# A change to a kernel

A Trainium2 kernel in Tile. Each change is traced through the code before it is run; then its result is given, and at the end why.

## The inputs

From the reference program:

~~~python
D_MODEL = 1024
BATCH = 1
SEQ = 1024
DEPTH = 2
GRID_W = 64
NA_HEAD_DIM = 64
NA_WIDTH = D_MODEL // 2
NA_HEADS = NA_WIDTH // NA_HEAD_DIM
NA_WIN_R = 8
NA_WIN_C = 16
HY_WIDTH = D_MODEL // 2
HY_SHORT = 3
HY_EMB = 33
HY_FFN = 64
HY_TARGET = 1e-2
HY_FAST_PCT = 0.3
HY_SLOW_PCT = 1.5
SG_WIDTH = D_MODEL // 2
SG_GROUPS = 8
SG_CHUNK = 128
CV_WIDTH = D_MODEL // 2
CV_KERNEL = 31
MLP_HIDDEN = 4 * D_MODEL
N_EVEN = (DEPTH + 1) // 2
N_ODD = DEPTH // 2
EPS = 1e-6
kernel_name = 'hybrid_natten_hyena_gmlp_conformer_encoder'
_first_inputs = setup_inputs
_narrow_inputs = setup_inputs
~~~

The reference program's inputs, by name, type and shape:

~~~text
x: float32 [1, 1024, 1024]
norm_g: float32 [2, 2, 1024]
ev_w_in: float32 [1, 1024, 3072]
ev_rpb: float32 [1, 8, 15, 31]
hy_conv_w: float32 [1, 3, 1536]
hy_conv_b: float32 [1, 1536]
hy_w1: float32 [1, 33, 64]
hy_b1: float32 [1, 64]
hy_w2: float32 [1, 64, 64]
hy_b2: float32 [1, 64]
hy_w3: float32 [1, 64, 64]
hy_b3: float32 [1, 64]
hy_freq: float32 [1, 64]
hy_w_out: float32 [1, 64, 1024]
hy_skip: float32 [1, 512]
ev_w_out: float32 [1, 1024, 1024]
od_w_in: float32 [1, 1024, 2048]
sg_ln_g: float32 [1, 512]
sg_ln_b: float32 [1, 512]
sg_w: float32 [1, 8, 128, 128]
sg_b: float32 [1, 8, 128]
cv_dw_w: float32 [1, 31, 512]
cv_dw_b: float32 [1, 512]
cv_ln_g: float32 [1, 512]
cv_ln_b: float32 [1, 512]
od_w_out: float32 [1, 1024, 1024]
mlp_w1: float32 [2, 1024, 4096]
mlp_w2: float32 [2, 4096, 1024]
final_g: float32 [1024]
~~~

## The kernel

This version passes the check below. Parts that the changes do not touch are left out, as marked.

~~~python
import math
from itertools import chain
from contextlib import ExitStack
import numpy as np
import concourse.bass as bass
import concourse.tile as tile
from concourse import mybir
F32 = mybir.dt.float32
F32R = mybir.dt.float32r
AF = mybir.ActivationFunctionType
ALU = mybir.AluOpType
AX = mybir.AxisListType
PSUM = bass.MemoryType.PSUM
P = 128
D = 1024
T = 1024
HB = 512
EPS = 1e-6
MASKED = -1e30
SIDE_TAPS = (12, 12, 12, 15)
LEAD = 11
CONV_SPAN = 175
NORM_LEAD = 2
SGU_SIDE = (1, 4)
RING = 2
TAP_SPAN = (34.0, 38.0, 38.0, 38.0)
MULT_ENG = lambda nc: nc.vector
GATE_ENG = lambda nc: nc.vector
V_NG = 0
V_FG = 32
V_CW = 40
V_CB = 76
V_SKIP = 88
V_DW = 92
V_DB = 216
V_CG = 220
V_CLB = 224
V_SB = 228
V_FB = 236
NV = 240
class Builder:
    def __init__(self, ctx, tc, A, out):
        self.tc, self.nc, self.A, self.out = tc, tc.nc, A, out
        nc = self.nc
        pool = lambda name, bufs, **k: ctx.enter_context(tc.tile_pool(name=name, bufs=bufs, **k))
        self.const = pool("const", 1)
        self.sm = pool("sm", 4)
        self.wr = pool("wr", 2)
        self.wp = pool("wp", 2)
        self.pp = pool("parts", 16)
        self.ar = pool("ar", 15)
        self.ps = pool("ps", 8, space=PSUM)
        self.dr = pool("dr", 1, space=bass.MemoryType.DRAM)
        self.vec = self.const.tile([P, NV], F32, name="vec")
        nc.sync.dma_start(out=self.vec, in_=A["vec"])
        self.ident = self.const.tile([P, P], F32, name="ident")
        nc.sync.dma_start(out=self.ident, in_=A["ident"])
        self.ones = self.const.tile([P, P], F32, name="ones")
        nc.vector.memset(self.ones, 1.0)
        self.zeros = self.const.tile([P, P], F32, name="zeros")
        nc.vector.memset(self.zeros, 0.0)
        self.panels = []
        self.pending = None
        self.tails, self.early = [], []
        self.wp2 = None
        self.limit, self.split_eng = 1 << 30, nc.gpsimd
        self.x0d = [self.dr.tile([P, 1024], F32, name=f"x0d{c}") for c in range(4)]
        self.w2d = [self.dr.tile([P, 1024], F32, name=f"w2d{c}") for c in range(4)]
        self.attd = [self.dr.tile([P, 1024], F32, name=f"attd{c}") for c in range(4)]
        self.ud = self.dr.tile([4, P, 2, HB], F32, name="ud")
        self.bd = [[self.dr.tile([P, 1024], F32, name=f"bd{k}{q}") for q in range(4)] for k in range(2)]
        self.hspec = [[self.dr.tile([P, 1024], F32, name=f"hs{k}{q}") for q in range(4)] for k in range(2)]
        self.raw, self.split, self.used = {}, {}, 0
        self.extra = -1
    def tx(self, dt=F32):
        return self.xp.tile([P, 1024], dt, name="tx", tag="tx")
    def tp(self):
        return self.pp.tile([P, 1024], F32R, name="tp", tag="tp")
    def t4(self, dt=F32):
        return self.ar.tile([P, 1024], dt, name="t4", tag="t4")
    def t2(self, dt=F32):
        return self.k2.tile([P, HB], dt, name="t2", tag="t2")
    def bank(self):
        return self.ps.tile([P, HB], F32, name="bank", tag="bank")
    def v(self, col, p=slice(0, P)):
        return self.vec[p, col:col + 1]
    def hi_lo(self, src, hi, lo, eng=None):
        self.nc.scalar.copy(out=hi, in_=src)
        (eng or self.nc.vector).tensor_tensor(out=lo, in0=src, in1=hi.bitcast(F32), op=ALU.subtract)
    def split4(self, src, tile=None):
        tile = tile or (lambda: self.t4(F32R))
        hi, lo = tile(), tile()
        self.hi_lo(src, hi, lo)
        return hi, lo
    def load_parts(self, src, raw, tile):
        t = raw()
        self.nc.sync.dma_start(out=t, in_=src)
        return self.split4(t, tile)
    def _load(self, i):
        if i < min(len(self.panels), self.limit) and i not in self.raw:
            r = self.wr.tile([P, 1024], F32, name="wraw", tag="wraw")
            self.nc.sync.dma_start(out=r, in_=self.panels[i])
            self.raw[i] = r
    def _split(self, i):
        if i < min(len(self.panels), self.limit) and i not in self.split:
            self._load(i)
            if i == self.extra:
                hi, lo = self.tp(), self.tp()
            else:
                pool = self.wp2 if self.wp2 is not None and i % 3 == 2 else self.wp
                hi = pool.tile([P, 1024], F32R, name="whi", tag="whi")
                lo = pool.tile([P, 1024], F32R, name="wlo", tag="wlo")
            self.hi_lo(self.raw.pop(i), hi, lo, self.split_eng)
            self.raw[i] = None
            self.split[i] = (hi, lo)
    def panel(self, ahead=1):
        i = self.used
        self.used += 1
        for k in range(i, i + 1 + ahead):
            self._split(k)
        self._load(i + 1 + ahead)
        return self.split.pop(i) if i in self.split else None
    def mm3(self, out, lhs, rhs, start, stop):
        (lh, ll), (rh, rl) = lhs, rhs
        mm = self.nc.tensor.matmul
        mm(out=out, lhsT=lh, rhs=rh, start=start, stop=False)
        mm(out=out, lhsT=lh, rhs=rl, start=False, stop=False)
        mm(out=out, lhsT=ll, rhs=rh, start=False, stop=stop)
    def inv_sqrt(self, var, n):
        nc = self.nc
        s = self.sm.tile([P, 8], F32, name="is_s", tag="is_s")
        r = self.sm.tile([P, 8], F32, name="is_r", tag="is_r")
        t = self.sm.tile([P, 8], F32, name="is_t", tag="is_t")
# ... lines 134 to 139 left out
        o = self.sm.tile([P, 8], F32, name="is_o", tag="is_o")
        nc.vector.tensor_tensor(out=o[:, :n], in0=r[:, :n], in1=t[:, :n], op=ALU.mult)
        return o
    def token_sums(self, acc, b=None, start=True, stop=True, n=8):
        b = self.bank() if b is None else b
        for j in range(n):
            self.nc.tensor.matmul(out=b[:, j:j + 1], lhsT=acc[:, j * P:(j + 1) * P], rhs=self.ones[:, 0:1],
                                  start=start and j == 0, stop=stop and j == n - 1)
        return b
    def spread_half(self, c):
        b = self.bank()
        for j in range(c.shape[1]):
            self.nc.tensor.matmul(out=b[:, j * P:(j + 1) * P], lhsT=c[:, j:j + 1].broadcast_to([P, P]),
                                  rhs=self.ident, start=True, stop=True)
        return b
    def spread(self, c, o=None):
        o = self.t4() if o is None else o
        for h in range(2):
            self.nc.scalar.copy(out=o[:, h * HB:(h + 1) * HB], in_=self.spread_half(c[:, 4 * h:4 * h + 4]))
        return o
    def rstd(self, acc, n, got):
        b = self.token_sums(acc)
        var = self.sm.tile([P, 8], F32, name="var", tag="var")
        self.nc.vector.tensor_scalar(out=var, in0=b[:, 0:8], scalar1=1.0 / n, scalar2=EPS,
                                     op0=ALU.mult, op1=ALU.add)
        got.append(self.inv_sqrt(var, 8))
        yield
        got.append(self.spread(got[0]))
        yield
    def first_panels(self, xg, acc):
        got = []
        steps = self.rstd(acc, D, got)
        def parts():
            yield xg[:2]
            next(steps)
            yield xg[:5]
            next(steps)
            yield xg
        self.two_panels(parts())
        return got
    def add_square(self, acc, x, first):
        nc = self.nc
        if first:
            nc.scalar.activation(out=acc, in_=x, func=AF.Square)
        else:
            s = self.t4()
            nc.scalar.activation(out=s, in_=x, func=AF.Square)
            nc.vector.tensor_tensor(out=acc, in0=acc, in1=s, op=ALU.add)
    def scaled_parts(self, x, gcol):
        hi, lo = self.tp(), self.tp()
        self.nc.scalar.activation(out=hi, in_=x, func=AF.Identity, scale=self.v(gcol))
        self.nc.vector.scalar_tensor_tensor(out=lo, in0=x, scalar=self.v(gcol), in1=hi.bitcast(F32),
                                            op0=ALU.mult, op1=ALU.subtract)
        return hi, lo
    def scaled_input(self):
        nc = self.nc
        xg, acc = [], self.t4()
# ... lines 197 to 207 left out
        var = self.sm.tile([P, 8], F32, name="var", tag="var")
        nc.vector.tensor_scalar(out=var, in0=b[:, 0:8], scalar1=1.0 / D, scalar2=EPS, op0=ALU.mult, op1=ALU.add)
        self.rb = self.rbp.tile([P, 1024], F32, name="rb")
# ... lines 211 to 252 left out
        res = []
# ... lines 254 to 266 left out
    def dft(self, terms, kc, evac):
        b = self.bank()
        n = 2 * len(terms)
        i = 0
        for pan, cs, x in terms:
            for rc in range(2):
                s = slice(cs * HB + rc * 256 + kc * P, cs * HB + rc * 256 + (kc + 1) * P)
                self.mm3(b, (pan[0][:, s], pan[1][:, s]),
                         (x[0][:, rc * HB:(rc + 1) * HB], x[1][:, rc * HB:(rc + 1) * HB]),
                         i == 0, i == n - 1)
                i += 1
        evac(b)
    def filters(self, st):
# ... lines 280 to 282 left out
        first = [True]
        def squares(h):
            s = self.t4()
            nc.scalar.activation(out=s, in_=h, func=AF.Square)
            if first[0]:
                nc.gpsimd.tensor_tensor(out=ss, in0=s[:, :HB], in1=s[:, HB:], op=ALU.add)
                first[0] = False
            else:
                for i in range(2):
                    nc.gpsimd.tensor_tensor(out=ss, in0=ss, in1=s[:, i * HB:(i + 1) * HB], op=ALU.add)
        re, im = slice(0, HB), slice(HB, 1024)
        b = {}
        for q in (0, 2, 1, 3):
# ... lines 296 to 306 left out
            for kc in range(2):
# ... lines 308 to 319 left out
                else:
                    def onto(x, op, flip=False):
                        return lambda k: nc.vector.tensor_tensor(out=x, in0=k if flip else x, in1=x if flip else k, op=op)
                    self.dft([(pan, 0, gp)], kc, onto(b[1, kc][:, re], ALU.add))
# ... lines 324 to 333 left out
        var = self.sm.tile([P, 8], F32, name="var", tag="var")
        nc.vector.tensor_copy(out=var[:, :4], in_=k[:, :4])
        sc = self.inv_sqrt(var[:, :4], 4)
        self.fscale = self.const.tile([P, 4], F32, name="fscale")
        nc.vector.tensor_copy(out=self.fscale, in_=sc[:, :4])
    def filter_spectrum(self):
        for kc in range(2):
            b = []
            for q in range(4):
                t = self.tx()
                self.nc.sync.dma_start(out=t, in_=self.bd[kc][q])
                b.append(t)
            for k, t in enumerate(self.butterfly(b, [self.nc.gpsimd, self.nc.vector], -1, self.tx())):
                self.nc.sync.dma_start(out=self.hspec[kc][k], in_=t)
                yield 1.0
    def butterfly(self, x, eng, sign, n):
        e = lambda i: eng[i % len(eng)]
        e(0).tensor_tensor(out=n, in0=x[0], in1=x[2], op=ALU.subtract)
        e(1).tensor_tensor(out=x[0], in0=x[0], in1=x[2], op=ALU.add)
        e(0).tensor_tensor(out=x[2], in0=x[1], in1=x[3], op=ALU.subtract)
        e(1).tensor_tensor(out=x[1], in0=x[1], in1=x[3], op=ALU.add)
        return self.second_half([x[0], x[1]], [n, x[2]], x[3], eng, sign)
    def second_half(self, s, d, n, eng, sign):
        e = lambda i: eng[i % len(eng)]
        re, im = slice(0, HB), slice(HB, 1024)
        e(0).tensor_tensor(out=n, in0=s[0], in1=s[1], op=ALU.add)
        e(1).tensor_tensor(out=s[0], in0=s[0], in1=s[1], op=ALU.subtract)
        m, p = s[1], d[0]
        e(0).tensor_tensor(out=m[:, re], in0=d[0][:, re], in1=d[1][:, im], op=ALU.add)
        e(1).tensor_tensor(out=m[:, im], in0=d[0][:, im], in1=d[1][:, re], op=ALU.subtract)
        e(0).tensor_tensor(out=p[:, re], in0=d[0][:, re], in1=d[1][:, im], op=ALU.subtract)
        e(1).tensor_tensor(out=p[:, im], in0=d[0][:, im], in1=d[1][:, re], op=ALU.add)
        return [n, m, s[0], p] if sign < 0 else [n, p, s[0], m]
    def project(self, pan, act, evac, chunks=range(8)):
        for _ in self.project_steps(pan, act, evac, chunks):
            pass
    def project_steps(self, pan, act, evac, chunks=range(8)):
        chunks = list(chunks)
        bs = [self.bank(), self.bank()]
        for n, c in enumerate(chunks):
            for h in range(2):
                hs = slice(h * HB, (h + 1) * HB)
                s = slice(n * P, (n + 1) * P)
                self.mm3(bs[h], (pan[0][:, s], pan[1][:, s]), (act[c][0][:, hs], act[c][1][:, hs]),
                         n == 0, n == len(chunks) - 1)
            if n == 4:
                while self.tails:
                    self.tails.pop(0)()
            yield 1.3
        for h in range(2):
            evac(bs[h], slice(h * HB, (h + 1) * HB))
    def two_panels(self, xg_steps, each=None):
        pans = [self.panel(1), self.panel(0)]
        banks = [[self.bank(), self.bank()] for _ in pans]
        c = 0
        for n, xg in enumerate(xg_steps):
# ... lines 390 to 399 left out
    def first_products(self):
        hid, got = self.filter_hidden(), {}
        def steps():
            for xg in self.scaled_input():
                got["xg"] = xg
                yield xg
        def each(n):
            if n in (1, 3, 5, 7):
                got["st"] = next(hid)
        self.two_panels(steps(), each)
        return got["xg"], got["st"]
    def panel_product(self, xg, evac):
        if self.early:
            for h, b in enumerate(self.early.pop(0)):
                evac(b, slice(h * HB, (h + 1) * HB))
        else:
            yield from self.project_steps(self.panel(), xg, evac)
    def hyena_in(self, c, xg):
        nc, rb = self.nc, self.rb
        ys = {}
        for part in (1, 2, 0):
            p = self.t4()
            def evac(b, hs):
                nc.vector.tensor_tensor(out=p[:, hs], in0=b, in1=rb[:, hs], op=ALU.mult)
            yield from self.panel_product(xg, evac)
            y = self.t4()
            k = 4 * part + c
            w = [self.v(V_CW + 12 * j + k) for j in range(3)]
            nc.vector.tensor_scalar(out=y, in0=p, scalar1=w[1], scalar2=self.v(V_CB + k),
                                    op0=ALU.mult, op1=ALU.add)
            nc.vector.scalar_tensor_tensor(out=y[:, 1:], in0=p[:, :T - 1], scalar=w[0], in1=y[:, 1:],
                                           op0=ALU.mult, op1=ALU.add)
            nc.vector.scalar_tensor_tensor(out=y[:, :T - 1], in0=p[:, 1:], scalar=w[2], in1=y[:, :T - 1],
                                           op0=ALU.mult, op1=ALU.add)
            ys[part] = y
            if part == 2:
                u = ys[1]
                nc.gpsimd.tensor_tensor(out=u, in0=ys[2], in1=ys[1], op=ALU.mult)
        def tail():
            uv = u.rearrange("p (r q) -> p q r", q=4)
            for rc in range(2):
                b = self.bank()
                for q in range(4):
                    nc.tensor.transpose(out=b[:, q * P:(q + 1) * P],
                                        in_=uv[:, q, rc * P:(rc + 1) * P], identity=self.ident)
                t = self.t2()
                nc.scalar.copy(out=t, in_=b)
                nc.sync.dma_start(
                    out=self.ud[:, :, rc, c * P:(c + 1) * P].rearrange("q r c -> r q c"),
                    in_=t.rearrange("r (q c) -> r q c", q=4))
            nc.sync.dma_start(out=self.x0d[c], in_=ys[0])
            w2 = self.t4()
            nc.vector.scalar_tensor_tensor(out=w2, in0=u, scalar=self.v(V_SKIP + c), in1=ys[0],
                                           op0=ALU.mult, op1=ALU.mult)
            nc.sync.dma_start(out=self.w2d[c], in_=w2)
        self.tails.append(tail)
    def qkv(self, i, xg, res):
        nc, rb = self.nc, self.rb
        q, k, v = self.t4(), self.t4(), self.t4()
        yield from self.project_steps(self.panel(), xg, lambda b, hs: nc.vector.scalar_tensor_tensor(
            out=q[:, hs], in0=b, scalar=0.125, in1=rb[:, hs], op0=ALU.mult, op1=ALU.mult))
        yield from self.project_steps(self.panel(), xg, lambda b, hs: nc.vector.tensor_tensor(
            out=k[:, hs], in0=b, in1=rb[:, hs], op=ALU.mult))
        qk = [self.queries_keys(hb, q, k) for hb in range(2)]
        yield from self.project_steps(self.panel(), xg, lambda b, hs: nc.vector.tensor_tensor(
            out=v[:, hs], in0=b, in1=rb[:, hs], op=ALU.mult))
        yield 0.5
        vs = self.values(v)
        res[i] = [(qk[hb], vs[hb]) for hb in range(2)]
        yield 0.5
    def queries_keys(self, hb, q, k):
        nc = self.nc
        a, z = slice(64 * hb, 64 * hb + 64), slice(64 - 64 * hb, 128 - 64 * hb)
        sq, kh, kl = self.t4(F32R), self.t4(F32R), self.t4(F32R)
        nc.scalar.copy(out=sq[a], in_=q[a])
        nc.vector.tensor_tensor(out=sq[z], in0=q[a], in1=sq.bitcast(F32)[a], op=ALU.subtract)
        nc.scalar.copy(out=kh[a], in_=k[a])
        nc.gpsimd.tensor_tensor(out=kl[a], in0=k[a], in1=kh.bitcast(F32)[a], op=ALU.subtract)
        nc.sync.dma_start(out=kh.bitcast(F32)[z], in_=kh.bitcast(F32)[a])
        nc.sync.dma_start(out=kl.bitcast(F32)[z], in_=kl.bitcast(F32)[a])
        return sq, kh, kl
    def values(self, v):
        nc = self.nc
        vs = [self.t4(F32R), self.t4(F32R)]
        for g in range(2):
            b = self.bank()
            for j in range(4):
                nc.tensor.transpose(out=b[:, j * P:(j + 1) * P], in_=v[:, (4 * g + j) * P:(4 * g + j + 1) * P],
# ... lines 488 to 496 left out
    def softmax(self, R, qk, edge, inner):
# ... lines 498 to 504 left out
        e = self.epool.tile([P, 640], F32, name="e", tag="e")
        m = None
        for lo, hi in pieces:
            b = self.bank()
            for i, kk in enumerate((kh, kl)):
                nc.tensor.matmul(out=b[:, :hi - lo], lhsT=sq[:, R * P:(R + 1) * P],
                                 rhs=kk[:, j0 * P + lo:j0 * P + hi], start=(i == 0), stop=(i == 1))
            m2 = self.sm.tile([P, 1], F32, name="mx", tag="mx")
            nc.vector.tensor_tensor_reduce(
                out=e[:, lo:hi], in0=b[:, :hi - lo], in1=tab[:, off + lo:off + hi],
                scale=-1.0, scalar=(3e38 if m is None else m), op0=ALU.add, op1=ALU.min, accum_out=m2)
            m = m2
        sm = self.sm.tile([P, 1], F32, name="sum", tag="sum")
        nc.scalar.activation(out=e[:, :n], in_=e[:, :n], func=AF.Exp, bias=m, scale=-1.0, accum_out=sm)
        ri = self.sm.tile([P, 1], F32, name="ri", tag="ri")
# ... lines 520 to 525 left out
    def heads(self, i, forms, last):
        nc = self.nc
        o = self.t4()
        for hb in range(2):
            hd = 2 * i + hb
            qk, vs = forms[i][hb]
            edge = self.bpool.tile([P, 896], F32, name="edge", tag="edge")
            inner = self.bpool.tile([P, 640], F32, name="inner", tag="inner")
            nc.sync.dma_start(out=edge, in_=self.A["bias"][hd][:, :896])
            nc.sync.dma_start(out=inner, in_=self.A["bias"][hd][:, 896:1536])
            for u in range(4):
                probs = []
                for R in (2 * u, 2 * u + 1):
                    probs.append(self.softmax(R, qk, edge, inner))
                    yield 0.5
                if self.pending is not None:
                    yield from self.values_product(*self.pending)
                self.pending = (i, hb, u, probs, vs, o)
        if last:
            yield from self.values_product(*self.pending)
            self.pending = None
    def values_product(self, i, hb, u, probs, vs, o):
        nc = self.nc
        half, rp = u // 2, u % 2
        a = slice(64 * hb, 64 * hb + 64)
        if rp == 0:
            self.ob = self.bank()
        ob = self.ob
        first, last = min(j0 for _, j0, _ in probs), max(j0 + n for _, j0, n in probs)
        pts = []
        for jp in range(first, last, 2):
            b = self.bank()
            for jj in range(2):
                for r, (e, j0, n) in enumerate(probs):
                    j = jp + jj - j0
                    nc.tensor.transpose(out=b[:, (2 * jj + r) * P:(2 * jj + r + 1) * P],
                                        in_=e[:, j * P:(j + 1) * P] if 0 <= j < n else self.zeros,
                                        identity=self.ident)
            pt = self.t2(F32R), self.t2(F32R)
            self.hi_lo(b, pt[0], pt[1])
            pts.append(pt)
            yield 0.45
        yield 0.1
        for j in range(first, last):
            for k in range(2):
                p = pts[(j - first) // 2][k]
                nc.tensor.matmul(out=ob[:, rp * 256:(rp + 1) * 256], lhsT=vs[:, j * P:(j + 1) * P],
                                 rhs=p[:, ((j - first) % 2) * 256:((j - first) % 2 + 1) * 256],
                                 start=(j == first and k == 0), stop=(j == last - 1 and k == 1))
        yield 1.0
        if rp == 1:
            t = self.t2()
            nc.scalar.copy(out=t[0:64], in_=ob[64:128])
            nc.vector.tensor_tensor(out=o[a, half * HB:(half + 1) * HB], in0=ob[0:64], in1=t[0:64], op=ALU.add)
            if hb == 1 and half == 1:
                nc.sync.dma_start(out=self.attd[i], in_=o)
    def conv_forward(self, res):
        nc = self.nc
        re, im = slice(0, HB), slice(HB, 1024)
        us = [self.load_parts(self.ud[q].rearrange("r k c -> r (k c)"), self.t4, self.tp) for q in range(4)]
        for q in range(4):
            u = us[q]
            pan = self.panel()
            for kc in range(2):
                if q < 2:
                    res[kc][1][q] = self.t4()
                else:
                    res[kc][0][q - 2] = self.t4()
                for cs, sl in ((0, re), (1, im)):
                    def evac(b):
                        d = res[kc][1][q % 2][:, sl]
                        if q < 2:
                            nc.scalar.copy(out=d, in_=b)
                        else:
                            nc.vector.tensor_tensor(out=res[kc][0][q - 2][:, sl], in0=b, in1=d, op=ALU.add)
                            nc.vector.tensor_tensor(out=d, in0=d, in1=b, op=ALU.subtract)
                    self.dft([(pan, cs, u)], kc, evac)
                    yield 1.3
    def conv_spectrum(self, res, z):
        nc = self.nc
        ve, po = nc.vector, nc.gpsimd
        re, im = slice(0, HB), slice(HB, 1024)
        for kc in range(2):
            sp = self.second_half(res[kc][0], res[kc][1], self.t4(), [ve, po], -1)
            yield 6.0
            for k in range(4):
                h = self.t4()
                nc.sync.dma_start(out=h, in_=self.hspec[kc][k])
                x = sp[k]
                m1, m2 = self.t4(), self.t4()
                x3 = x.rearrange("p (c n) -> p c n", c=2)
                hb = lambda sl: h[:, sl].rearrange("p (o n) -> p o n", o=1).broadcast_to([P, 2, HB])
                ve.tensor_tensor(out=m1.rearrange("p (c n) -> p c n", c=2), in0=x3, in1=hb(re), op=ALU.mult)
                po.tensor_tensor(out=m2.rearrange("p (c n) -> p c n", c=2), in0=x3, in1=hb(im), op=ALU.mult)
                ve.tensor_tensor(out=x[:, re], in0=m1[:, re], in1=m2[:, im], op=ALU.subtract)
                ve.tensor_tensor(out=x[:, im], in0=m1[:, im], in1=m2[:, re], op=ALU.add)
                yield 3.0
            zz = self.butterfly(sp, [ve, po], +1, self.t4())
            yield 8.0
            z.append([self.split4(t, self.tp) for t in zz])
            yield 4.0
    def conv_inverse(self, z):
        nc = self.nc
        ve, po = nc.vector, nc.gpsimd
        hy = [self.t4() for _ in range(4)]
        x0, w2 = [], []
        for c in range(4):
            t, w = self.t4(), self.t4()
            nc.sync.dma_start(out=t, in_=self.x0d[c])
            nc.sync.dma_start(out=w, in_=self.w2d[c])
            x0.append(t.rearrange("p (r q) -> p q r", q=4))
            w2.append(w.rearrange("p (r q) -> p q r", q=4))
        for q in range(4):
            pan = self.panel()
            for cp in range(2):
                b = self.bank()
                for c in (2 * cp, 2 * cp + 1):
                    ob = b[:, (c % 2) * 256:(c % 2 + 1) * 256]
                    n = 0
                    for kc in range(2):
                        for cs in range(2):
                            l = slice(cs * HB + c * P, cs * HB + (c + 1) * P)
                            r = slice(cs * HB + kc * 256, cs * HB + (kc + 1) * 256)
                            zt = z[kc][q]
                            self.mm3(ob, (zt[0][:, l], zt[1][:, l]), (pan[0][:, r], pan[1][:, r]), n == 0, n == 3)
                            n += 1
                    t = self.t2()
                    ve.scalar_tensor_tensor(out=t[:, :256], in0=ob, scalar=self.fscale[:, c:c + 1],
                                            in1=x0[c][:, q, :], op0=ALU.mult, op1=ALU.mult)
                    po.tensor_tensor(out=hy[c].rearrange("p (r q) -> p q r", q=4)[:, q, :], in0=t[:, :256],
                                     in1=w2[c][:, q, :], op=ALU.add)
        return hy
    def take_residual(self, f, x, xs, acc, gcol, parts, store=None):
        xs.append(x)
        if store is not None:
            self.nc.sync.dma_start(out=store[f], in_=x)
        self.add_square(acc, x, f == 0)
        if gcol is not None:
            parts.append(self.scaled_parts(x, gcol + f))
    def out_half(self, act, xs, source, last=None):
        for pq in range(4):
            pan = self.panel()
            for ff in range(2):
                f = 2 * pq + ff
                if source is not None:
                    x = self.tx()
                    self.nc.sync.dma_start(out=x, in_=source(f))
                    xs.append(x)
                x = xs[f]
                yield from self.project_steps(
                    (pan[0][:, ff * HB:], pan[1][:, ff * HB:]), act,
                    lambda b, hs: self.nc.vector.tensor_tensor(out=x[:, hs], in0=b, in1=x[:, hs], op=ALU.add),
                    range(4))
                if last is not None:
                    last(f, x)
    def attended(self):
        res = []
        for t in self.attd:
            x = self.t4()
            self.nc.sync.dma_start(out=x, in_=t)
            res.append(self.split4(x, self.tp))
        return res
    def mlp(self, xs, xg, acc, gcol, keep):
        nc = self.nc
        _, rb = self.first_panels(xg, acc)
        h = {}
        def s1(c):
            t = self.t4(F32R), self.t4(F32R)
            h[c] = t
            def evac(b, hs):
                r = self.t2()
                nc.vector.scalar_tensor_tensor(out=r, in0=b, scalar=0.0, in1=rb[:, hs], op0=ALU.max, op1=ALU.mult)
                nc.scalar.activation(out=r, in_=r, func=AF.Square)
                self.hi_lo(r, t[0][:, hs], t[1][:, hs])
            run(self.panel_product(xg, evac))
        nb = 8
        acc2 = self.t4()
        parts, done = [], []
        store = None
        if keep is not None:
            store = [self.dr.tile([P, 1024], F32, name=f"xd{keep}{f}") for f in range(8)]
        def s2(b):
            for dq in range(4):
                pan = self.panel()
                for dd in range(2):
                    f = 2 * dq + dd
                    bs = [self.bank(), self.bank()]
                    for n in range(4):
                        for hh in range(2):
                            hs = slice(hh * HB, (hh + 1) * HB)
                            s = slice(n * 256 + dd * P, n * 256 + (dd + 1) * P)
                            self.mm3(bs[hh], (pan[0][:, s], pan[1][:, s]),
                                     (h[4 * b + n][0][:, hs], h[4 * b + n][1][:, hs]), n == 0, n == 3)
                    for hh in range(2):
                        hs = slice(hh * HB, (hh + 1) * HB)
                        nc.vector.tensor_tensor(out=xs[f][:, hs], in0=bs[hh], in1=xs[f][:, hs], op=ALU.add)
                    if b == nb - 1:
                        self.take_residual(f, xs[f], done, acc2, gcol, parts, store)
            for n in range(4):
                del h[4 * b + n]
        for kind, i in mlp_order():
            if kind == 2 and i == nb - 1 and gcol is None:
                return self.finish(xs, h)
            (s1 if kind == 1 else s2)(i)
        return done, parts, acc2, store
    def odd_mixer(self, xg, acc, store):
        rc, rb = self.first_panels(xg, acc)
        gated, conv, sums, xs, res = [], [], [], [], {}
        def products():
            self.split_eng = GATE_ENG(self.nc)
            for c in range(4):
                yield from self.gate(c, xg, rb, gated)
            u = [None] * 4
            vp = [(self.tx(F32R), self.tx(F32R)) for _ in range(4)]
            ln = self.tx()
            self.nc.sync.dma_start(out=ln.rearrange("p (k c) -> p k c", k=2), in_=self.A["lnrow"])
            self.split_eng = self.nc.vector
            yield from self.units(xg, rc, u, vp, ln)
            self.split_eng = self.nc.vector
            yield from self.sgu(u, vp, res)
        def convolution():
            nc = self.nc
            ring = [self.t4() for _ in range(RING)]
            for c in range(4):
                yield from self.depthwise(gated, c, conv, ring)
                if c == 1:
                    total = self.t4()
                    nc.gpsimd.tensor_tensor(out=total, in0=conv[0], in1=conv[1], op=ALU.add)
                elif c == 2:
                    nc.gpsimd.tensor_tensor(out=total, in0=total, in1=conv[c], op=ALU.add)
            sums.append(total)
        weave(products(), 133, convolution(), CONV_SPAN, lead=LEAD)
        weave(self.out_half(res["c"], xs, lambda f: store[f]), 1, self.conv_norm(conv, sums[0], res), 1, NORM_LEAD)
        parts, done, acc2 = [], [], self.t4()
        run(self.out_half(res["a"], xs, None, lambda f, x: self.take_residual(f, x, done, acc2, V_NG + 24, parts)))
        return done, parts, acc2
    def gate(self, c, xg, rb, gated):
        nc = self.nc
        w = [self.t2(), self.t2()]
        def sig(b, hs):
            t = w[hs.start // HB]
            nc.vector.tensor_tensor(out=t, in0=b, in1=rb[:, hs], op=ALU.mult)
            nc.scalar.activation(out=t, in_=t, func=AF.Sigmoid)
            MULT_ENG(nc).tensor_tensor(out=t, in0=t, in1=rb[:, hs], op=ALU.mult)
        yield from self.panel_product(xg, sig)
        a = self.t4()
        yield from self.panel_product(xg, lambda b, hs: nc.vector.tensor_tensor(
            out=a[:, hs], in0=b, in1=w[hs.start // HB], op=ALU.mult))
        gated.append(a)
    def units(self, xg, rc, u, vp, ln):
        v = []
        mv = self.sm.tile([P, 16], F32, name="mv", tag="mv")
        norm = self.sgu_norm(v, mv, ln, vp)
        for which in (1, 0):
            bs = [self.bank() for _ in range(8)]
            for pc in range(4):
                pan = self.panel()
                for t in range(8):
                    for cc in range(2):
                        c = 2 * pc + cc
                        s = slice(cc * HB, (cc + 1) * HB)
                        ts = slice(t * P, (t + 1) * P)
                        self.mm3(bs[t], (xg[c][0][:, ts], xg[c][1][:, ts]), (pan[0][:, s], pan[1][:, s]),
                                 c == 0, c == 7)
                    if pc == 3:
                        if which == 1:
# ... lines 792 to 795 left out
                            st = self.sm.tile([P, 6], F32, name="bn", tag="bn")
# ... lines 797 to 811 left out
        def span(j):
            s = j - 15
            o0, o1 = max(0, -s), T - max(0, s)
            return slice(o0, o1), slice(o0 + s, o1 + s)
# ... lines 816 to 843 left out
    def sgu_norm(self, v, mv, ln, vp):
        nc = self.nc
        mean, var = (mv.rearrange("p (t k) -> p k t", k=2)[:, k, :] for k in range(2))
        ve = self.sm.tile([P, 8], F32, name="var", tag="var")
# ... lines 848 to 864 left out
        pan = self.panel()
# ... lines 866 to 884 left out
        res = []
# ... lines 886 to 899 left out
    def conv_norm(self, conv, total, out):
# ... lines 901 to 917 left out
        var = self.sm.tile([P, 8], F32, name="var", tag="var")
# ... lines 919 to 922 left out
        yield 1.0
        res = []
        for c in range(4):
            nc.vector.tensor_tensor(out=conv[c], in0=conv[c], in1=rb, op=ALU.mult)
            nc.scalar.activation(out=conv[c], in_=conv[c], func=AF.Silu, scale=self.v(V_CG + c),
                                 bias=self.v(V_CLB + c))
            res.append(self.split4(conv[c], self.tp))
            yield 2.0
        out["a"] = res
    def finish(self, xs, h):
        nc = self.nc
        pans = [self.panel() for _ in range(4)]
        def scale(hs, w, acc, last):
            n = w // P
            b = self.token_sums(acc, stop=False, n=n)
            for k, q in enumerate(last):
                self.token_sums(q, b, start=False, stop=k == len(last) - 1, n=n)
            var = self.sm.tile([P, 8], F32, name="var", tag="var")
            nc.vector.tensor_scalar(out=var[:, :n], in0=b[:, :n], scalar1=1.0 / D, scalar2=EPS,
# ... lines 942 to 948 left out
            for f in range(8):
                x = xs[f][:, hs]
                if f % 4 == 3:
                    nc.scalar.activation(out=x, in_=x, func=AF.Copy, scale=self.v(V_FG + f))
                    nc.gpsimd.tensor_tensor(out=x, in0=x, in1=rs[:, :w], op=ALU.mult)
                else:
                    nc.vector.scalar_tensor_tensor(out=x, in0=x, scalar=self.v(V_FG + f), in1=rs[:, :w],
                                                   op0=ALU.mult, op1=ALU.mult)
                nc.sync.dma_start(out=self.out[:, f, hs], in_=x)
                yield
        steps = iter(())
        for lo, w in ((0, 512), (512, 512)):
            hs = slice(lo, lo + w)
            acc, last = self.t4(), []
            for f in range(8):
                pan, dd = pans[f // 2], f % 2
                b = self.bank()
                for n in range(4):
                    s = slice(n * 256 + dd * P, n * 256 + (dd + 1) * P)
                    self.mm3(b[:, :w], (pan[0][:, s], pan[1][:, s]), (h[28 + n][0][:, hs], h[28 + n][1][:, hs]), n == 0, n == 3)
                x = xs[f][:, hs]
                nc.vector.tensor_tensor(out=x, in0=b[:, :w], in1=x, op=ALU.add)
                q = acc if f == 0 else self.t4()
                nc.scalar.activation(out=q[:, :w], in_=x, func=AF.Square)
                if f > 5:
                    last.append(q)
                elif f:
                    nc.vector.tensor_tensor(out=acc[:, :w], in0=acc[:, :w], in1=q[:, :w], op=ALU.add)
                for _ in range((0, 1, 0, 0, 1, 2, 3, 3)[f]):
                    next(steps, None)
            steps = scale(hs, w, acc, last)
        run(steps)
    def build(self):
        A, nc = self.A, self.nc
        pn = self.panels
        hyena = lambda c: [A["w_in0"][12 + 4 * part + c] for part in (1, 2, 0)]
        heads = lambda i: [A["w_in0"][4 * part + i] for part in range(3)]
        pn += hyena(0) + hyena(1) + heads(0) + hyena(2) + heads(1) + heads(2) + hyena(3) + heads(3)
        for q in range(4):
            pn.append(A["dftf"][q])
        for pq in range(4):
            pn.append(A["w_out0"][0, pq])
        for q in range(4):
            pn.append(A["dfti"][q])
        for pq in range(4):
            pn.append(A["w_out0"][1, pq])
        self.mlp_panels(0)
        for c in range(4):
            pn.append(A["w_in1"][12 + c])
            pn.append(A["w_in1"][8 + c])
        for which in (1, 0):
            for pc in range(4):
                pn.append(A["w_in1t"][which, pc])
        pn.append(A["sgw"])
        for half in range(2):
            for pq in range(4):
                pn.append(A["w_out1"][half, pq])
        self.mlp_panels(1)
        forms, tc = {}, self.tc
        with tc.tile_pool(name="rbp", bufs=1) as self.rbp, tc.tile_pool(name="k2", bufs=13) as self.k2:
            with tc.tile_pool(name="xa", bufs=5) as self.xp:
                xg, st = self.first_products()
                run(self.hyena_in(0, xg))
                weave(self.hyena_in(1, xg), 32, self.filters(st), 40)
                weave(self.qkv(0, xg, forms), 32, self.filter_spectrum(), 10)
            with tc.tile_pool(name="ep", bufs=4) as self.epool, tc.tile_pool(name="bp", bufs=2) as self.bpool:
                weave(self.heads(0, forms, False), 24, chain(self.hyena_in(2, xg), self.qkv(1, xg, forms)), 64, -6)
                weave(self.heads(1, forms, False), 24, chain(self.qkv(2, xg, forms), self.hyena_in(3, xg)), 64)
                weave(self.heads(2, forms, False), 24, self.qkv(3, xg, forms), 32)
                while self.tails:
                    self.tails.pop(0)()
                res = [([None, None], [None, None]) for _ in range(2)]
                weave(self.heads(3, forms, True), 24, self.conv_forward(res), 22)
        with tc.tile_pool(name="k2", bufs=4) as self.k2, tc.tile_pool(name="xb", bufs=9) as self.xp, \
                tc.tile_pool(name="wp2", bufs=1) as self.wp2:
            z, xs = [], []
            self.split_eng = nc.vector
            weave(self.conv_spectrum(res, z), 60, self.out_half(self.attended(), xs, lambda f: A["xT"][:, f, :]), 41)
            hy = [self.split4(t, self.tp) for t in self.conv_inverse(z)]
            parts, done, acc = [], [], self.t4()
            run(self.out_half(hy, xs, None, lambda f, x: self.take_residual(f, x, done, acc, V_NG + 8, parts)))
            xs, parts, acc, store = self.mlp(xs, parts, acc, V_NG + 16, 0)
            xs, parts, acc = self.odd_mixer(parts, acc, store)
            self.extra = len(pn) - 1
            self.mlp(xs, parts, acc, None, None)
    def mlp_panels(self, l):
        for kind, i in mlp_order():
            if kind == 1:
                self.panels.append(self.A["w1"][l, i])
            else:
                for dq in range(4):
                    self.panels.append(self.A["w2"][l, i, dq])
def run(steps):
    for _ in steps:
        pass
def weave(a, na, b, nb, lead=0.0):
    done, left = [-lead, 0.0], [a, b]
    while left[0] is not None or left[1] is not None:
        k = 0 if left[1] is None or (left[0] is not None and done[0] / na <= done[1] / nb) else 1
        try:
            done[k] += next(left[k])
        except StopIteration:
            left[k] = None
def mlp_order():
    o = [(1, c) for c in range(6)]
    for b in range(8):
        o.append((2, b))
        if b < 7:
            o += [(1, 4 * b + c) for c in (6, 7, 8, 9) if 4 * b + c < 32]
    return o
def panels_fm(w):
    k, n = w.shape
    return np.ascontiguousarray(w.reshape(k // P, P, n // P, P).transpose(2, 1, 0, 3)).reshape(n // P, P, k)
def cols(v):
    v = np.asarray(v)
    return v.reshape(-1, P).T
def layouts(i):
    A = {}
    g = {k: np.asarray(v) for k, v in i.items()}
    f32 = np.float32
    A["xT"] = np.ascontiguousarray(g["x"][0].T.reshape(8, P, T).transpose(1, 0, 2))
    vec = np.zeros((P, NV), f32)
    vec[:, V_NG:V_NG + 32] = cols(g["norm_g"])
# ... lines 1072 to 1093 left out
    w = g["mlp_w2"].reshape(2, 8, 4, P, 4, 256)
    A["w2"] = np.ascontiguousarray(w.transpose(0, 1, 4, 3, 2, 5)).reshape(2, 8, 4, P, 1024)
    A["sgw"] = np.ascontiguousarray(g["sg_w"][0].transpose(2, 0, 1)).reshape(P, 1024)
    A["lnrow"] = np.ascontiguousarray(np.stack([np.broadcast_to(g[n][0][None], (P, HB))
# ... lines 1098 to 1121 left out
    for q in range(4):
        n = ((2 * k[None, :] + 1) * (4 * r[:, None] + q)) % 4096
        a = math.pi * n / 2048.0
        for cs, m in enumerate((np.cos(a), -np.sin(a))):
            fw[q, :, cs] = m.reshape(2, P, 256).transpose(1, 0, 2)
            iv[q, :, cs] = m.T.reshape(2, P, 256).transpose(1, 0, 2) / 1024.0
    A["dftf"] = fw.reshape(4, P, 1024)
    A["dfti"] = iv.reshape(4, P, 1024)
# ... lines 1130 to 1132 left out
    kc = np.arange(64)[None, None, None, :]
    cs = np.clip(qc - 8, 0, 48)
    ok = (kc >= cs) & (kc < cs + 16)
    tabs = []
    for d, inner in ((np.arange(-6, 8), False), (np.arange(-4, 6), True)):
        d = d[None, None, :, None]
        m = ok & (((d - a >= -4) & (d - a <= 3)) if inner else (d == d))
# ... lines 1140 to 1145 left out
def kernel(**inputs):
    import concourse.bacc as _bacc
    import concourse.tile as _tile
    from concourse.bass_utils import run_bass_kernel_spmd as _run
    nc = _bacc.Bacc("TRN2", target_bir_lowering=False, num_devices=1)
    arrays, A = {}, {}
    for name, a in layouts(inputs).items():
        arrays[f"in_{name}_dram"] = a
        A[name] = nc.dram_tensor(f"in_{name}_dram", a.shape, mybir.dt.from_np(a.dtype), kind="ExternalInput").ap()
    out = nc.dram_tensor("out_0_dram", (P, 8, T), F32, kind="ExternalOutput").ap()
# ... lines 1156 to 1162 left out
~~~

## The check

Each version is built for the chip and then run in the instruction-level simulator with its race detector on. The run must end, and the outputs must be finite and agree with the reference within bounds. A version can fail by a data race, a semaphore race, a deadlock, NaN or inf, wrong values, a read of memory that it has not written, or a refusal by the build. The simulator fills memory that was never written with NaN and refuses most reads of bytes that still belong to an earlier tile. Tile gives a tile its slot at its first write; tiles of one tag take their slots in the order in which the code first writes them, while other ready work may be reordered; a deadlock over slots is found when the kernel is built. The race detector takes semaphore waits and drains, with what follows from them, as order. Queue order serves between TensorE's matmuls and transposes, except in the row-tile case below; on another engine it does not order a compute instruction's write after an earlier compute instruction's read, whatever the distance. It also counts as data races, when nothing orders them, two engines on one PSUM bank and 32-partition quadrant, reads included; two matmuls from different row tiles of one tiling mode into one bank and quadrant; and two Pool instructions in which different Q7 cores both read or both write the same 16 partitions, the cores being counted from each operand's start partition. A wait on an engine's compute instruction covers its earlier compute instructions. Most reads of SBUF or PSUM bytes last written under another tensor's name are refused, padding included.

## Change 1, to the kernel above

~~~diff
--- before.py
+++ after.py
@@ -21,6 +21,7 @@
 LEAD = 11
 CONV_SPAN = 175
 NORM_LEAD = 2
+HEADS_SPAN = 50
 SGU_SIDE = (1, 4)
 RING = 2
 TAP_SPAN = (34.0, 38.0, 38.0, 38.0)
@@ -74,8 +75,8 @@
         self.extra = -1
     def tx(self, dt=F32):
         return self.xp.tile([P, 1024], dt, name="tx", tag="tx")
-    def tp(self):
-        return self.pp.tile([P, 1024], F32R, name="tp", tag="tp")
+    def tp(self, dt=F32R):
+        return self.pp.tile([P, 1024], dt, name="tp", tag="tp")
     def t4(self, dt=F32):
         return self.ar.tile([P, 1024], dt, name="t4", tag="t4")
     def t2(self, dt=F32):
@@ -582,15 +583,18 @@
     def conv_forward(self, res):
         nc = self.nc
         re, im = slice(0, HB), slice(HB, 1024)
-        us = [self.load_parts(self.ud[q].rearrange("r k c -> r (k c)"), self.t4, self.tp) for q in range(4)]
+        load = lambda q: self.load_parts(self.ud[q].rearrange("r k c -> r (k c)"), lambda: self.tp(F32), self.tp)
+        us = [load(0), load(1)]
         for q in range(4):
             u = us[q]
             pan = self.panel()
+            if q < 2:
+                us.append(load(q + 2))
             for kc in range(2):
                 if q < 2:
-                    res[kc][1][q] = self.t4()
+                    res[kc][1][q] = self.tp(F32)
                 else:
-                    res[kc][0][q - 2] = self.t4()
+                    res[kc][0][q - 2] = self.tp(F32)
                 for cs, sl in ((0, re), (1, im)):
                     def evac(b):
                         d = res[kc][1][q % 2][:, sl]
@@ -622,7 +626,8 @@
                 yield 3.0
             zz = self.butterfly(sp, [ve, po], +1, self.t4())
             yield 8.0
-            z.append([self.split4(t, self.tp) for t in zz])
+            parts = {k: self.split4(zz[k], self.tp) for k in (0, 3, 1, 2)}
+            z.append([parts[k] for k in range(4)])
             yield 4.0
     def conv_inverse(self, z):
         nc = self.nc
@@ -1014,16 +1019,15 @@
             with tc.tile_pool(name="ep", bufs=4) as self.epool, tc.tile_pool(name="bp", bufs=2) as self.bpool:
                 weave(self.heads(0, forms, False), 24, chain(self.hyena_in(2, xg), self.qkv(1, xg, forms)), 64, -6)
                 weave(self.heads(1, forms, False), 24, chain(self.qkv(2, xg, forms), self.hyena_in(3, xg)), 64)
-                weave(self.heads(2, forms, False), 24, self.qkv(3, xg, forms), 32)
-                while self.tails:
-                    self.tails.pop(0)()
-                res = [([None, None], [None, None]) for _ in range(2)]
-                weave(self.heads(3, forms, True), 24, self.conv_forward(res), 22)
+                res, z = [([None, None], [None, None]) for _ in range(2)], []
+                weave(self.heads(2, forms, False), 24, chain(self.qkv(3, xg, forms), self.conv_forward(res)), 54)
+                spectrum = self.conv_spectrum(res, z)
+                weave(self.heads(3, forms, True), HEADS_SPAN, spectrum, 60, whole=False)
         with tc.tile_pool(name="k2", bufs=4) as self.k2, tc.tile_pool(name="xb", bufs=9) as self.xp, \
                 tc.tile_pool(name="wp2", bufs=1) as self.wp2:
-            z, xs = [], []
+            xs = []
             self.split_eng = nc.vector
-            weave(self.conv_spectrum(res, z), 60, self.out_half(self.attended(), xs, lambda f: A["xT"][:, f, :]), 41)
+            weave(spectrum, 60, self.out_half(self.attended(), xs, lambda f: A["xT"][:, f, :]), 41)
             hy = [self.split4(t, self.tp) for t in self.conv_inverse(z)]
             parts, done, acc = [], [], self.t4()
             run(self.out_half(hy, xs, None, lambda f, x: self.take_residual(f, x, done, acc, V_NG + 8, parts)))
@@ -1041,9 +1045,9 @@
 def run(steps):
     for _ in steps:
         pass
-def weave(a, na, b, nb, lead=0.0):
+def weave(a, na, b, nb, lead=0.0, whole=True):
     done, left = [-lead, 0.0], [a, b]
-    while left[0] is not None or left[1] is not None:
+    while left[0] is not None or (whole and left[1] is not None):
         k = 0 if left[1] is None or (left[0] is not None and done[0] / na <= done[1] / nb) else 1
         try:
             done[k] += next(left[k])
~~~

### Trace

1. Hunks in order.
 - `HEADS_SPAN = 50`: a number for `weave`.
 - `tp(self, dt=F32R)`: tag `tp` (pool `parts`, 16 slots) may now hold F32 tiles of the same size.
 - `conv_forward`: raw loads and the eight `res` tiles move from tag `t4` (15 slots) to `tp`; loads 2 and 3 are issued inside the loop.
 - `conv_spectrum`: the splits go in order 0, 3, 1, 2, and the list is rebuilt in order 0 to 3.
 - `build`: the explicit tails loop goes, `conv_forward` is chained behind `qkv(3)` under `heads(2)`, and `conv_spectrum` starts under `heads(3)` and is resumed beside `out_half`.
 - `weave`: `whole=False` stops once `a` has ended.

2. Does the removed `while self.tails` loop leave `ud` unwritten? The last tail is appended at the end of `hyena_in(3)`, in the `heads(1)` weave. `qkv(3)` then runs `project_steps`, where `if n == 4:` pops every tail. The `conv_forward` loads of `self.ud[q]` come after all three projections of `qkv(3)`. That line closes it.

3. Panels. The list ends `hyena(3) + heads(3)`, then `dftf`, and use is `hyena_in(3)`, `qkv(3)`, `conv_forward`. The order is unchanged, and `conv_spectrum` calls no `panel()`.

4. Tag `t4` under `heads(2)`, where `qkv(3)` is now compressed (24 against 54). The yields of `heads` are 0.5 per softmax and 0.45 per block pair plus 1.1 per `values_product`. Lines of `softmax` that set `j0, n` are left out; with four- and five-block windows, as `e` of 640 columns allows, a head costs about 12.9.
 - `k` is evacuated after 20.8 units of `qkv`, when heads is at 9.45. Live: `forms[2]` 8, `q`, `k`, then `sq, kh, kl, sq, kh` make 15. `q` is last read by the second `sq[z]` subtract, so `kl` takes its slot.
 - `values(v)` falls at heads 14.35: `forms[2]` has 5 left, `o` 1, the new `qk` 6, `v` 1, `vs` 2, which is 15 of 15.
 Tight, but it fits in code order on these counts.

5. Tag `tp` in `conv_forward`. The 16 `xg` tiles are last read by the `v` projection, earlier in the code. Then come raw, hi, lo for q = 0 and 1 (6 first writes, raws released by their splits), the same for q = 2 and 3, and the `res` tiles. Even keeping every hi/lo (8) with all `res` (8), the total is 16, and `us[0]`, `us[1]` are finished before q = 2 and 3 write theirs. Raws reuse slots early. No shortage.

6. Which tiles does `conv_spectrum` keep? For one `kc`, `second_half` gets s0, s1, d0, d1 (all `tp`) and a `t4` tile n, and returns `[n, m, s[0], p]` with m = s1 and p = d0. d1 is released. So three `tp` tiles stay live per `kc`: s1, s0, d0.
 `butterfly` then has x = [n, s1, s0, d0] and a second `t4` tile n2. It ends with `return [n, p, s[0], m]`, which is [d0, n2, n, s1]; s0 is released. `zz[0]` and `zz[3]` are `tp` tiles, which explains the 0, 3, 1, 2 order.
 Splits alone: for kc = 0, four tiles of `res[1]` plus two is 6, rising to 12 after all splits. For kc = 1: 8 + 2, then 12, 11, 13, 12, 14, 16. On its own, the spectrum fits the 16 slots.

7. Where is the spectrum suspended? Its yields are 6, then 3 × 4, then 8, then 4 per `kc`: marks 6, 18, 26, 30, 36, 48, 56, 60. `heads(3)` yields 8.0 for softmaxes and nine `values_product` passes (one pending, eight own), about 27.8 in all. It can hardly be less than 21.95, since even one block pair per pass gives 9 × 1.55 + 8.
 The second side is advanced when `done_a/50 > done_b/60`. The piece at mark 26 (the kc = 0 splits) runs once heads passes 21.67. The piece at 30 runs after 25.0: `second_half` for kc = 1. The piece at 36 would need more than 30, which is not reached. Heads ends, and `whole=False` leaves the generator after the second `second_half`.
 At that place `tp` holds z[0] with 8 tiles and s1, s0, d0 of kc = 1: 11 live.

8. The resuming line is `weave(spectrum, 60, self.out_half(self.attended(), ...), 41)`. The argument `self.attended()` is an ordinary call, so its code precedes any further spectrum step. It does `res.append(self.split4(x, self.tp))` four times: eight `tp` tiles, first written before those of z[1].
 Slots: 16 − 11 = 5, so c = 0 and c = 1 get hi and lo, and c = 2 gets hi. Its lo needs a sixth slot.

9. Can a release come from work that is not itself blocked? The kc = 1 multiplications and `butterfly` write only `t4` tiles and existing tiles. `forms[3]` is finished, so `t4` has room for h, m1, m2 and n2. They can proceed, and s0 is released. Lo of c = 2 takes that slot. Now z[0] holds 8, attended holds 6, and d0 and s1 (`zz[0]` and `zz[3]`) hold 2: all 16.

10. Who frees a slot for the hi tile of c = 3?
 - z[0] is read only in `conv_inverse`, which accumulates `for kc in range(2)` per bank, so it also needs z[1].
 - `zz[0]` and `zz[3]` are released by their splits, whose hi tiles are first written after that of c = 3 under the same tag.
 - The attended tiles are released after the last projection of the first `out_half`. Each of those projections runs `range(4)`, so it needs `act[3]`, the blocked tile.
 All three holders wait for the blocked first write. The cycle is closed, and no engine timing alters it.

11. Could the earlier shape have had the same cycle? There `res` lay in `t4`, so at the corresponding time `tp` held attended 8 plus z[0] 8 = 16; only z[1] waited, for `out_half`, which needed nothing from it. The two extra residents `zz[0]` and `zz[3]` are the difference.

12. Remaining places. Closing pools `ep`, `bp` and the first `k2` while the spectrum is suspended does no harm, as it uses only `t4`, `tp` and `hspec`. `attd[3]` is stored by `heads(3)` with `last` True, before `attended` reads it. `hspec` is written in the `qkv(0)` weave. The rebuilt list `[parts[k] for k in range(4)]` restores the order `conv_inverse` expects.

13. Weighing. Steps 2 to 6 and 12 close. The `tp` cycle of steps 8 to 10 is certain on every schedule that keeps the first-write order, and the build meets it while it allocates slots, before any simulated instruction. The forecast is a deadlock over tag `tp`, with the fourth `attended` split waiting on the kc = 1 spectrum splits behind it.

Verdict before the run: it deadlocks (chance of passing: 5 in 100).

### Result

The version deadlocked.

~~~text
DeadlockException: Deadlock detected!
Tile whi_4940 (needed by I-4942, InstTensorCopy from kernel.py::89) is waiting for a slot of tag 'whi' (without tag= or offset=, a tile's tag is its name) of pool 'wp' (bufs=2); all of that tag's slots are held by whi_3986, whi_4858.
Tile wraw_5010 (needed by I-5011, InstDMACopy from kernel.py::103) is waiting for a slot of tag 'wraw' (without tag= or offset=, a tile's tag is its name) of pool 'wr' (bufs=2); all of that tag's slots are held by wraw_4862, wraw_4944.
Tile whi_5006 (needed by I-5008, InstTensorCopy from kernel.py::89) is waiting for a slot of tag 'whi' (without tag= or offset=, a tile's tag is its name) of pool 'wp2' (bufs=1); all of that tag's slots are held by whi_4757.
Tile bank_4948 (needed by I-4950, InstMatmult from kernel.py::127) is waiting for a slot of tag 'bank' (without tag= or offset=, a tile's tag is its name) of pool 'ps' (bufs=8); all of that tag's slots are held by bank_4765, bank_4766, bank_4811, bank_4812, bank_4866, bank_4867, bank_4912, bank_4913.
Tile tp_4745 (needed by I-4747, InstTensorCopy from kernel.py::89) is waiting for a slot of tag 'tp' (without tag= or offset=, a tile's tag is its name) of pool 'parts' (bufs=16); all of that tag's slots are held by tp_3758, tp_4037, tp_4594, tp_4595, tp_4598, tp_4599, tp_4602, tp_4603, tp_4606, tp_4607, tp_4727, tp_4728, tp_4733, tp_4734, tp_4739, tp_4740.
If the tiles on a line above must be live at the same time, raise bufs= for their tag or give some of them another tag.
  line 1160, in kernel: with _tile.TileContext(nc, schedule_with_timeline_sim=True) as tc:
~~~

## Trying a fix

Step 10 found this cycle. Waiting `tp_4745` is the fourth attended hi. Of the 16 holders, `tp_4594` to `tp_4607` are z[0], `tp_4727` to `tp_4740` are six attended tiles, and `tp_3758` and `tp_4037` are d0 and s1, kept by the in-place products.

~~~diff
--- before.py
+++ after.py
@@ -622,6 +622,7 @@
                 ve.tensor_tensor(out=m1.rearrange("p (c n) -> p c n", c=2), in0=x3, in1=hb(re), op=ALU.mult)
                 po.tensor_tensor(out=m2.rearrange("p (c n) -> p c n", c=2), in0=x3, in1=hb(im), op=ALU.mult)
-                ve.tensor_tensor(out=x[:, re], in0=m1[:, re], in1=m2[:, im], op=ALU.subtract)
-                ve.tensor_tensor(out=x[:, im], in0=m1[:, im], in1=m2[:, re], op=ALU.add)
+                ve.tensor_tensor(out=m1[:, re], in0=m1[:, re], in1=m2[:, im], op=ALU.subtract)
+                ve.tensor_tensor(out=m1[:, im], in0=m1[:, im], in1=m2[:, re], op=ALU.add)
+                sp[k] = m1
                 yield 3.0
             zz = self.butterfly(sp, [ve, po], +1, self.t4())
~~~

Each product now stays in its `t4` tile `m1`, so s1, s0 and d0 leave `tp` after their multiplications, and z[0] with all attended parts makes exactly 16. The risk moves to `t4` under `heads(3)`: at k = 2 the count is at most `forms[3]` 8, `o` 1, two kept products, `h`, `m1`, `m2`, or 14 of 15. By k = 3 the first head's three query and key tiles are past their last use. A later fault hidden by the deadlock remains possible. Chance of passing: 84 in 100.

The patched version passed the check.

The run confirms that the cycle is gone and that tag `t4` has room; the patched version was not run on a chip. The patch cures the fault for the check. The resumed spectrum and its overlap stay, at the price of more `t4` pressure; the split order 0, 3, 1, 2 loses its purpose. The forecast's 14 of 15 rests partly on the left-out window lines of `softmax`. Giving the attended parts `t4` tiles was another place to mend.

## Why change 1 failed

The rule is the stated one: tiles of one tag are first written in the order in which the code writes them. A later split can therefore not take a slot ahead of a blocked one to release its source.

On a chip. The build stops while the instructions are being ordered, so no program exists and nothing reaches a chip.

The trace in hindsight. Steps 8 to 10 decided it and hold: 16 − 11 = 5 free slots, a sixth from s0, then the hi tile of c = 3 blocked. The holders also show that the kc = 0 splits came before the attended ones. Steps 4 and 7 rest partly on the left-out window lines of `softmax`. The message has no `t4` line, and the patched version passed with more tiles in that tag, so the `t4` count of step 4 is not contradicted. Whether the second `second_half` was issued before the suspension is not shown, but the same two `res` tiles would remain.

To carry over. When tiles move to a shared tag and a generator is suspended across a call that writes that tag, list the residents at the suspension point and check that enough of them for the coming first writes can be released without a first write that is itself blocked or that the code places behind the blocked one under the same tag. Not every resident has to be: in the patched version z[0] keeps its eight slots.
